# A change to a kernel

A Trainium2 kernel in Tile. Each change is traced through the code before it is run; then its result is given, and at the end why.

## The inputs

From the reference program:

~~~python
D_MODEL = 1024
BATCH = 1
SEQ = 256
DEPTH = 2
HEAD_DIM = 64
N_MOBA_HEADS = 8
N_FOX_HEADS = 8
N_ATTN_HEADS = N_MOBA_HEADS + N_FOX_HEADS
ATTN_WIDTH = N_ATTN_HEADS * HEAD_DIM
ROPE_DIMS = HEAD_DIM // 4
ROPE_THETA = 500000.0
MOBA_BLOCK = 256
MOBA_TOPK = 3
MOBA_QCHUNK = 64
FOX_QBLOCK = 128
FOX_BIAS_MEAN = 2.0
D_RNN = 1280
N_RNN_BLOCKS = 10
RNN_BLOCK_W = D_RNN // N_RNN_BLOCKS
CONV_WIDTH = 4
RG_C = 8.0
D_FF = 2816
N_EXPERTS = 8
TOP_K = 2
D_EXPERT = 3584
MOE_BLOCK = 256
N_EVEN_LAYERS = (DEPTH + 1) // 2
N_ODD_LAYERS = DEPTH // 2
NORM_EPS = 1e-6
kernel_name = "hybrid_moba_fox_rglru_moe"
~~~

The reference program's inputs, by name, type and shape:

~~~text
x: float32 [1, 256, 1024]
c: float32 [1, 1024]
w_ada: float32 [2, 1024, 6144]
b_ada: float32 [2, 6144]
norm_g: float32 [2, 4, 1024]
attn_w_in: float32 [1, 1024, 3080]
fox_b_f: float32 [1, 8]
attn_w_out: float32 [1, 1024, 1024]
ffn_w_gate: float32 [1, 1024, 2816]
ffn_w_up: float32 [1, 1024, 2816]
ffn_w_down: float32 [1, 2816, 1024]
lru_w_in: float32 [1, 1024, 2560]
lru_conv_w: float32 [1, 4, 1280]
lru_conv_b: float32 [1, 1280]
lru_w_a: float32 [1, 10, 128, 128]
lru_b_a: float32 [1, 1280]
lru_w_x: float32 [1, 10, 128, 128]
lru_b_x: float32 [1, 1280]
lru_lambda: float32 [1, 1280]
lru_w_out: float32 [1, 1280, 1024]
moe_w_router: float32 [1, 1024, 8]
moe_b_router: float32 [1, 8]
moe_w_gate: float32 [1, 8, 1024, 3584]
moe_w_up: float32 [1, 8, 1024, 3584]
moe_w_down: float32 [1, 8, 3584, 1024]
~~~

## The kernel

This version passes the check below. Parts that the changes do not touch are left out, as marked.

~~~python
from contextlib import ExitStack
import concourse.bass as bass
import concourse.tile as tile
from concourse.bass import ds
from concourse import mybir
from concourse._compat import with_exitstack
F32 = mybir.dt.float32
F32R = mybir.dt.float32r
BF16 = mybir.dt.bfloat16
U32 = mybir.dt.uint32
I32 = mybir.dt.int32
AF = mybir.ActivationFunctionType
ALU = mybir.AluOpType
AX = mybir.AxisListType
PSUM = bass.MemoryType.PSUM
P = 128
D = 1024
S = 256
KT = 8
EPS = 1e-6
NEG = -1.0e30
N_RNN = 10
N_EXP = 8
N_CH = 7
SUB = 1024
NRAW = 8
NHL = 5
SM_SPEC = [
# ... lines 29 to 33 left out
SM = {}
# ... lines 35 to 38 left out
SM_COLS = _o
CAPS = [256, 128, 128, 64, 64, 64, 64]
MOE_ORDER = [(u, c) for u in (0, 2, 3) for c in range(N_CH)]
# ... lines 42 to 45 left out
def unit_order(chunks):
    out, prev = [], None
    for u, c in chunks:
        out += [(u, c, 0), (u, c, 1)]
        if prev:
            out.append((*prev, 2))
        prev = (u, c)
    return out + [(*prev, 2)]
def dense_plan():
    def ada(layer, s):
        return [("ada", layer, s, j) for j in range(KT)]
    def mix(main, fill):
        out, nf = [], len(fill) // 2
        nm = len(main) // 2
        done = 0
        for i in range(nm):
            out += main[2 * i:2 * i + 2]
            want = min(nf, -(-(i + 1) * nf * 6 // (nm * 5)))
            while done < want:
                out += fill[2 * done:2 * done + 2]
                done += 1
        return out + fill[2 * done:]
    plan = ada(0, 1) + ada(0, 0)
    att = [("v", h, i) for h in range(2) for i in range(4)]
# ... lines 70 to 88 left out
    plan += mix(lru[:10], ada(1, 5)) + lru[10:]
    assert len(plan) % 2 == 0
    return plan
@with_exitstack
def trunk_kernel(ctx, tc, xin, cbc, sm_d, at_d, wd, wm, out, stage=9):
    nc = tc.nc
    ctx.enter_context(tc.manual_schedule())
    V, A, T, G, SY = nc.vector, nc.scalar, nc.tensor, nc.gpsimd, nc.sync
    const = ctx.enter_context(tc.tile_pool(name="const", bufs=1))
    raws = ctx.enter_context(tc.tile_pool(name="raws", bufs=NRAW))
    hl = ctx.enter_context(tc.tile_pool(name="hl", bufs=NHL))
    tmp = ctx.enter_context(tc.tile_pool(name="tmp", bufs=2))
    ps = ctx.enter_context(tc.tile_pool(name="ps", bufs=1, space=PSUM))
    def bank(tag, bufs=1, dt=F32, shape=(P, 512)):
        return ps.tile(list(shape), dt, name=tag, tag=tag, bufs=bufs)
    def wbank():
        return bank("B", 4)
    x = const.tile([P, 2, D], F32, name="x")
    sm = const.tile([P, SM_COLS], F32, name="sm")
    pd = ExitStack()
    poolD = pd.enter_context(tc.tile_pool(name="poolD", bufs=1))
    cond = poolD.tile([P, D], F32, name="cond")
    SY.dma_start(cond, cbc)
    modc = const.tile([P, 96], F32, name="modc")
    mhalf = const.tile([P, 2], F32, name="mhalf")
    G.memset(mhalf, -0.5)
    def C(name):
        o, w = SM[name]
        return sm[:, o:o + w]
    ident = C("ident")
    A.activation(cond, cond, AF.Silu)
    class Stream:
        def __init__(s, pages, kinds):
            s.pages, s.kinds = pages, kinds
            s.dma_at = 0
            s.at = 0
            s.raw = {}
            s.ready = []
            s.held = 0
        def load(s, n=NRAW):
            while s.dma_at < len(s.pages) and s.dma_at < s.at // 2 + n:
                t = raws.tile([P, 2 * SUB], F32, name="raw")
                src = s.pages[s.dma_at]()
                SY.dma_start(t, src if len(src.shape) == 2 else src.rearrange("a p c -> p (a c)"))
                s.raw[s.dma_at] = t
                s.dma_at += 1
        def step(s):
            s.load()
            kind = s.kinds[s.at]
            src = s.raw[s.at // 2][:, (s.at % 2) * SUB:(s.at % 2 + 1) * SUB]
            s.at += 1
            if kind[0] == "ada":
                _, layer, which, j = kind
                col = layer * 48 + which * 8 + j
                V.tensor_tensor_reduce(src, src, cond, 1.0, 0.0, op0=ALU.mult, op1=ALU.add,
                                       accum_out=modc[:, col:col + 1])
            elif kind[0] != "pad":
                hi = hl.tile([P, SUB], F32R, name="whi")
                lo = hl.tile([P, SUB], F32R, name="wlo")
                A.activation(hi, src, AF.Copy)
                V.tensor_tensor(lo, src, hi.bitcast(F32), op=ALU.subtract)
                s.ready.append((hi, lo, kind))
        def fill(s, cap=NHL):
            s.load()
            while s.at < len(s.kinds):
                k = s.kinds[s.at][0]
                if len(s.ready) + s.held >= cap and (k not in ("ada", "pad") or cap < NHL):
                    break
                s.step()
            s.load()
        def next(s, want=None):
            if not s.ready:
                s.fill(s.held + 1)
            hi, lo, kind = s.ready.pop(0)
            assert want is None or kind[0] == want, (kind, want)
            s.held += 1
            return hi, lo, kind
        def done(s, n=1):
            s.held -= n
            s.fill()
    plan = dense_plan()
    n_dense = wd.shape[0]
    assert n_dense == len(plan) // 2
    pages = [lambda i=i: wd[i] for i in range(n_dense)]
    kinds = list(plan)
    regs = {}
    def ranked(r, i):
        def get():
            if r not in regs:
                regs[r] = SY.value_load(regs["perm"][0:1, r:r + 1], min_val=0, max_val=N_EXP - 1)
            return wm[ds(regs[r], 1), i]
        return get
# ... lines 181 to 186 left out
    ws = Stream(pages, kinds)
    def mods(layer, which):
        o = layer * 48 + which * 8
        return modc[:, o:o + 8], C("ada_b")[:, o:o + 8]
    def norm_g(layer, i):
        o = (layer * 4 + i) * 8
        return C("norm_g")[:, o:o + 8]
    def pre_mod(layer, sc, sh, gi):
        a = const.tile([P, 8], F32, name="modA", bufs=2)
        b = const.tile([P, 8], F32, name="modB", bufs=2)
        m, bias = mods(layer, sc)
        V.scalar_tensor_tensor(a, m, 1.0, bias, op0=ALU.add, op1=ALU.add)
        V.tensor_tensor(a, a, norm_g(layer, gi), op=ALU.mult)
        m, bias = mods(layer, sh)
        V.tensor_tensor(b, m, bias, op=ALU.add)
        return a, b
    grow = const.tile([P, D], F32, name="grow")
    def gate_rows(layer, which, gi):
        g = tmp.tile([P, 8], F32, name="gcol")
        m, bias = mods(layer, which)
        V.tensor_tensor(g, m, bias, op=ALU.add)
        V.tensor_tensor(g, g, norm_g(layer, gi), op=ALU.mult)
        for h in range(2):
            b = wbank()
            for k in range(4):
                T.matmul(b[:, k * P:(k + 1) * P], g[:, h * 4 + k:h * 4 + k + 1].to_broadcast([P, P]),
                         ident, start=True, stop=True)
            A.activation(grow[:, h * 512:(h + 1) * 512], b, AF.Copy)
    def rstd(parts):
        v = tmp.tile([P, 1], F32, name="var", bufs=4)
        V.scalar_tensor_tensor(v, parts[:, 0:1], EPS, parts[:, 1:2], op0=ALU.add, op1=ALU.add)
        r = tmp.tile([P, 1], F32, name="rstd", bufs=4)
        G.tensor_tensor(r, v, mhalf[:, 0:1], op=ALU.pow)
        return r
    def sumsq(src_halves):
        parts = tmp.tile([P, 2], F32, name="parts", bufs=4)
        for h in range(2):
            sq = tmp.tile([P, 512], BF16, name="sq", bufs=1)
            A.activation(sq, src_halves[h], AF.Square, scale=1.0 / 32, accum_out=parts[:, h:h + 1])
        return parts
    def new_xs():
        return const.tile([P, 2, D], F32, name="xs", tag="xs", bufs=1)
    def pre_norm(tt, xs):
        r = rstd(sumsq([x[:, tt, :512], x[:, tt, 512:]]))
        for h in range(2):
            c = slice(h * 512, (h + 1) * 512)
            V.tensor_scalar(xs[:, tt, c], x[:, tt, c], r, None, op0=ALU.mult)
    def post_norm(tt, y):
        r = rstd(sumsq(y))
        yg = tmp.tile([P, D], F32, name="yg", bufs=1)
        for h in range(2):
            V.tensor_tensor(yg[:, h * 512:(h + 1) * 512], y[h], grow[:, h * 512:(h + 1) * 512],
                            op=ALU.mult)
        for h in range(2):
            c = slice(h * 512, (h + 1) * 512)
            V.scalar_tensor_tensor(x[:, tt, c], yg[:, c], r, x[:, tt, c], op0=ALU.mult, op1=ALU.add)
    def transposes(xs, tt, banks):
        for k in range(KT):
            T.transpose(banks[k // 2][:, (k % 2) * 256 + tt * P:(k % 2) * 256 + (tt + 1) * P],
                        xs[:, tt, k * P:(k + 1) * P], ident)
    def split(hi, lo, v32, act=False):
        if act:
            A.activation(hi, v32, AF.Copy)
        else:
            V.tensor_copy(hi, v32)
        V.tensor_tensor(lo, v32, hi.bitcast(F32), op=ALU.subtract)
    def make_hT(banks, a, b, pool, lo=True, fill=False):
        h32 = None if lo else pool.tile([P, KT, S], F32, name="h32", bufs=1)
        hi = pool.tile([P, KT, S], F32R, name="hThi", tag="hThi", bufs=1) if lo else None
        lw = pool.tile([P, KT, S], F32R, name="hTlo", tag="hTlo", bufs=1) if lo else None
        for k in range(KT):
            v32 = pool.tile([P, S], F32, name="v32", bufs=2) if lo else h32[:, k]
            A.activation(v32, banks[k // 2][:, (k % 2) * 256:(k % 2) * 256 + 256], AF.Identity,
                         scale=a[:, k:k + 1], bias=b[:, k:k + 1])
            if lo:
                split(hi[:, k], lw[:, k], v32)
            if fill and k % 2:
                ws.fill(k // 2 + 1)
        return h32, hi, lw
    def mm3(o, lh, ll, rh, rl, start, stop):
        T.matmul(o, lh, rh, start=start, stop=False)
        T.matmul(o, lh, rl, start=False, stop=False)
        T.matmul(o, ll, rh, start=False, stop=stop)
    def wstat(o, w, hi, lo):
        wh, wl, _ = w
        for k in range(KT):
            c = slice(k * P, (k + 1) * P)
            mm3(o, wh[:, c], wl[:, c], hi[:, k], lo[:, k], k == 0, k == KT - 1)
    def y_banks():
        return [[bank("y0"), bank("y1")], [bank("t", 2), bank("t", 2)]]
    def down(Y, tt, yh, yl, w, start, stop):
        for h in range(2):
            c = slice(h * 512, (h + 1) * 512)
            mm3(Y[tt][h], yh, yl, w[0][:, c], w[1][:, c], start, stop)
    def finish(Y, last, nxt):
        banks = None
        xs = new_xs() if nxt else None
        for tt in range(2):
            for i, (w, yh, yl, st) in enumerate(last):
                down(Y, tt, yh(tt), yl(tt), w, st, i == len(last) - 1)
            if tt == 1:
                ws.done(len(last))
            post_norm(tt, Y[tt])
            if nxt:
                pre_norm(tt, xs)
        if nxt:
            banks = [wbank() for _ in range(4)]
            for tt in range(2):
                transposes(xs, tt, banks)
        return banks, xs
    def store():
        SY.dma_start(out.rearrange("(t p) d -> p t d", p=P), x)
    pa = ExitStack()
    poolA = pa.enter_context(tc.tile_pool(name="poolA", bufs=1))
    qk32 = {}
    for j in range(8):
        for kind in "qk":
            qk32[kind, j] = poolA.tile([P, S], F32, name=f"{kind}32_{j}")
    vhi = poolA.tile([P, 2, D], F32R, name="vhi")
    vlo = poolA.tile([P, 2, D], F32R, name="vlo")
    id8 = poolA.tile([8, 8], F32R, name="id8")
    c8h = poolA.tile([8, S], F32R, name="c8h")
    c8l = poolA.tile([8, S], F32R, name="c8l")
    pb = ExitStack()
    poolH = pb.enter_context(tc.tile_pool(name="poolH", bufs=1))
    at = poolH.tile([P, 640], F32, name="at")
    cosT, sinT, rot = at[:, 0:256], at[:, 256:512], at[:, 512:640]
    ws.load(2)
    SY.dma_start(x, xin.rearrange("(t p) d -> p t d", p=P))
    ws.load(4)
    SY.dma_start(sm, sm_d)
    ws.load()
    xs = new_xs()
    banks = [wbank() for _ in range(4)]
    for tt in range(2):
        pre_norm(tt, xs)
        transposes(xs, tt, banks)
    wf_hi = poolH.tile([P, 64], F32R, name="wf_hi")
    wf_lo = poolH.tile([P, 64], F32R, name="wf_lo")
    split(wf_hi, wf_lo, C("wf"))
    V.tensor_copy(id8, ident[:8, :8])
    for i in range(16):
        ws.step()
    ma, mb = pre_mod(0, 1, 0, 0)
    ws.load()
    SY.dma_start(at, at_d)
    _, hi, lo = make_hT(banks, ma, mb, poolH, fill=True)
    ws.fill()
    for h in range(2):
        vb = [bank("y0"), bank("y1")] if h == 0 else [bank("t", 2), bank("t", 2)]
        for i in range(4):
            w = ws.next("v")
            for kk in range(2):
                k = 2 * i + kk
                c = slice(kk * 512, kk * 512 + 512)
                for tt in range(2):
                    t = slice(tt * P, tt * P + P)
                    mm3(vb[tt], hi[:, k, t], lo[:, k, t], w[0][:, c], w[1][:, c], k == 0, k == 7)
            ws.done()
        for tt in range(2):
            c = slice(h * 512, h * 512 + 512)
            A.activation(vhi[:, tt, c], vb[tt], AF.Copy)
            V.tensor_tensor(vlo[:, tt, c], vb[tt], vhi[:, tt, c].bitcast(F32), op=ALU.subtract)
    fb = wbank()
    for k in range(KT):
        c = slice(k * 8, k * 8 + 8)
        mm3(fb[:8, :S], wf_hi[:, c], wf_lo[:, c], hi[:, k], lo[:, k], k == 0, k == 7)
    z = poolH.tile([8, S], F32, name="fz")
    A.activation(z, fb[:8, :S], AF.Identity, bias=C("bf")[:8])
    za = poolH.tile([8, S], F32, name="fza")
    V.scalar_tensor_tensor(za, z, -1.0, z, op0=ALU.mult, op1=ALU.max)
    A.activation(za, za, AF.Exp, scale=-1.0)
    A.activation(za, za, AF.Ln, bias=1.0)
    V.scalar_tensor_tensor(z, z, 0.0, za, op0=ALU.min, op1=ALU.subtract)
    V.tensor_scalar(z, z, -8.0, None, op0=ALU.mult)
    ones8 = poolH.tile([8, S], F32, name="ones8")
    V.memset(ones8, 1.0)
    V.tensor_tensor_scan(za, ones8, z, 0.0, op0=ALU.mult, op1=ALU.add)
    split(c8h, c8l, za)
    def rope_tail(kind, j, rb):
        q32 = qk32[kind, j]
        t2 = poolH.tile([P, S], F32, name="rt2", bufs=2)
        V.tensor_tensor(t2, rb[:, :S], sinT, op=ALU.mult)
        G.tensor_tensor(q32, q32, cosT, op=ALU.mult)
        V.tensor_tensor(q32, t2, q32, op=ALU.add)
    pend = None
    for i in range(16):
        w = ws.next()
        kind, j = w[2]
        b = wbank()
        wstat(b[:, :S], w, hi, lo)
        ws.done()
        if pend:
            rb = wbank()
            T.matmul(rb[:, :S], rot, qk32[pend], start=True, stop=True)
            rope_tail(*pend, rb)
            pend = None
        A.activation(qk32[kind, j], b[:, :S], AF.Copy)
        if j < 4:
            pend = (kind, j)
    pb.close()
    pb = ExitStack()
    poolB = pb.enter_context(tc.tile_pool(name="poolB", bufs=1))
    gate_rows(0, 2, 1)
    mask = C("mask")
    pts = []
    for i in range(2):
        ph = poolB.tile([P, 512], F32R, name=f"pth{i}")
        pl = poolB.tile([P, 512], F32R, name=f"ptl{i}")
        V.memset(ph[:, 384:512].bitcast(F32), 0.0)
        V.memset(pl[:, 384:512].bitcast(F32), 0.0)
        pts.append((ph, pl))
    def halves(p):
        sp = []
        for kind in "qk":
            a = poolB.tile([P, S], F32R, name=kind + "hi", bufs=2)
            b = poolB.tile([P, S], F32R, name=kind + "lo", bufs=2)
            split(a, b, qk32[kind, p], True)
            sp += [a, b]
        return sp
    def scores(p, sp):
        qh, ql, kh, kl = sp
        mx = poolB.tile([P, 4], F32, name="mx", bufs=2)
        res = []
        for hh in range(2):
            r = slice(hh * 64, hh * 64 + 64)
            sb = wbank()
            for tt in range(2):
                t = slice(tt * P, tt * P + P)
                o = sb[:, tt * S:(tt + 1) * S]
                if p >= 4:
                    head = (p - 4) * 2 + hh
                    one = id8[:, head:head + 1].to_broadcast([8, P])
                    T.matmul(o, one, c8h, start=True, stop=False)
                    T.matmul(o, one, c8l, start=False, stop=False)
                mm3(o, qh[r, t], ql[r, t], kh[r], kl[r], p < 4, True)
            pr = poolB.tile([P, 384], F32, name="pr", bufs=4)
            V.tensor_tensor_reduce(pr[:, :P], sb[:, :P], mask[:, P:], 1.0, -3.0e38, op0=ALU.add,
                                   op1=ALU.max, accum_out=mx[:, hh * 2:hh * 2 + 1])
            V.tensor_tensor_reduce(pr[:, P:], sb[:, S:], mask, 1.0, -3.0e38, op0=ALU.add, op1=ALU.max,
                                   accum_out=mx[:, hh * 2 + 1:hh * 2 + 2])
            res.append(pr)
        V.tensor_scalar(mx, mx, -0.125, None, op0=ALU.mult)
        return res, mx
    def exps(res, mx):
        sums = poolB.tile([P, 4], F32, name="sums", bufs=2)
        for hh in range(2):
            for tt in range(2):
                c = slice(0, P) if tt == 0 else slice(P, 384)
                j = hh * 2 + tt
                A.activation(res[hh][:, c], res[hh][:, c], AF.Exp, scale=0.125, bias=mx[:, j:j + 1],
                             accum_out=sums[:, j:j + 1])
        return sums
    def norms(res, sums):
        V.reciprocal(sums, sums)
        for hh in range(2):
            for tt in range(2):
                c = slice(0, P) if tt == 0 else slice(P, 384)
                r = sums[:, hh * 2 + tt:hh * 2 + tt + 1]
                if tt:
                    V.tensor_scalar(res[hh][:, c], res[hh][:, c], r, None, op0=ALU.mult)
                else:
                    A.activation(res[hh][:, c], res[hh][:, c], AF.Copy, scale=r)
    def turn(p, res):
        for hh in range(2):
            pr = res[hh]
            b = wbank()
            T.transpose(b[:, 0:P], pr[:, P:2 * P], ident)
            T.transpose(b[:, P:2 * P], pr[:, 0:P], ident)
            T.transpose(b[:, 2 * P:3 * P], pr[:, 2 * P:3 * P], ident)
            ph, pl = pts[hh]
            A.activation(ph[:, :384], b[:, :384], AF.Copy)
            V.tensor_tensor(pl[:, :384], b[:, :384], ph[:, :384].bitcast(F32), op=ALU.subtract)
    def heads_out(p):
        b = wbank()
        c = slice(p * P, p * P + P)
        for hh in range(2):
            ph, pl = pts[hh]
            for kt in range(2):
                t = slice(kt * 256, kt * 256 + 256)
                mm3(b[:, hh * 256:hh * 256 + 256], vhi[:, kt, c], vlo[:, kt, c], ph[:, t], pl[:, t],
                    kt == 0, kt == 1)
        oh = poolB.tile([P, S], F32R, name="oh", bufs=2)
        ol = poolB.tile([P, S], F32R, name="ol", bufs=2)
        for hh in range(2):
            r = slice(hh * 64, hh * 64 + 64)
            src = b[r, hh * 256:hh * 256 + 256]
            A.activation(oh[r], src, AF.Copy)
            V.tensor_tensor(ol[r], src, oh[r].bitcast(F32), op=ALU.subtract)
        return oh, ol
    Y = y_banks()
    def o_of(t):
        return lambda tt: t[:, (1 - tt) * P:(2 - tt) * P]
    probs, outs = {}, {}
    sp = halves(0)
    for p in range(10):
        if p < 8:
            res, mx = scores(p, sp)
        if 0 <= p - 1 < 8:
            turn(p - 1, probs.pop(p - 1))
        if p < 8:
            sums = exps(res, mx)
            if p < 7:
                sp = halves(p + 1)
            norms(res, sums)
            probs[p] = res
        if 0 <= p - 2 < 7:
            w = ws.next("wo")
            oh, ol = outs.pop(p - 2)
            for tt in range(2):
                down(Y, tt, o_of(oh)(tt), o_of(ol)(tt), w, p == 2, False)
        if 0 <= p - 1 < 8:
            outs[p - 1] = heads_out(p - 1)
        if 0 <= p - 2 < 7:
            ws.done()
    w = ws.next("wo")
    oh, ol = outs.pop(7)
    ma, mb = pre_mod(0, 4, 3, 2)
    banks, _ = finish(Y, [(w, o_of(oh), o_of(ol), False)], stage > 1)
    if stage == 1:
        store()
        pb.close(); pa.close(); pd.close()
        return
    pb.close()
    pa.close()
    pa = ExitStack()
    poolH = pa.enter_context(tc.tile_pool(name="poolF", bufs=1))
    _, hi, lo = make_hT(banks, ma, mb, poolH)
    Y = y_banks()
    for c in range(6):
        n = 4 if c < 5 else 2
        bs = [wbank() for _ in range(n)]
        acts = []
        for j in range(n):
            w = ws.next("fg")
            wstat(bs[j][:, :S], w, hi, lo)
            ws.done()
        for j in range(n):
            w = ws.next("fu")
            wstat(bs[j][:, S:], w, hi, lo)
            ws.done()
            sg = poolH.tile([P, S], F32, name="sg", bufs=2)
            A.activation(sg, bs[j][:, :S], AF.Silu)
            a32 = poolH.tile([P, S], F32, name="a32", bufs=2)
            V.tensor_tensor(a32, sg, bs[j][:, S:], op=ALU.mult)
            ah = poolH.tile([P, S], F32R, name="ah", bufs=5)
            al = poolH.tile([P, S], F32R, name="al", bufs=5)
            split(ah, al, a32, True)
            acts.append((ah, al))
        def part(t):
            return lambda tt: t[:, tt * P:(tt + 1) * P]
        if c == 4:
            gate_rows(0, 5, 3)
        if c < 5:
            for j in range(n):
                w = ws.next("fd")
                for tt in range(2):
                    down(Y, tt, part(acts[j][0])(tt), part(acts[j][1])(tt), w, c == 0 and j == 0, False)
                ws.done()
        else:
            last = []
            for j in range(n):
                last.append((ws.next("fd"), part(acts[j][0]), part(acts[j][1]), False))
            ma, mb = pre_mod(1, 1, 0, 0)
            banks, _ = finish(Y, last, stage > 2)
    if stage == 2:
        store()
        pa.close(); pd.close()
        return
    pa.close()
    pa = ExitStack()
    poolR = pa.enter_context(tc.tile_pool(name="poolR", bufs=1))
    _, hi, lo = make_hT(banks, ma, mb, poolR)
    lam = C("lam")
    s8 = poolR.tile([P, N_RNN], F32, name="s8")
    s4 = poolR.tile([P, N_RNN], F32, name="s4")
    e1 = poolR.tile([P, N_RNN], F32, name="e1")
    e2 = poolR.tile([P, N_RNN], F32, name="e2")
    e3 = poolR.tile([P, N_RNN], F32, name="e3")
    msk = poolR.tile([P, N_RNN], F32, name="msk")
    V.scalar_tensor_tensor(e1, lam, -1.0, lam, op0=ALU.mult, op1=ALU.max)
    A.activation(e1, e1, AF.Exp, scale=-1.0)
    V.tensor_scalar(e2, e1, 1.0, None, op0=ALU.add)
    A.activation(s8, e2, AF.Ln)
    V.tensor_scalar(e2, e2, -1.0, None, op0=ALU.add)
    V.tensor_scalar(msk, e2, 0.0, None, op0=ALU.is_equal)
    V.tensor_tensor(e3, e2, msk, op=ALU.add)
    V.reciprocal(e3, e3)
    V.tensor_tensor(s8, s8, e1, op=ALU.mult)
    V.tensor_tensor(s8, s8, e3, op=ALU.mult)
    V.tensor_tensor(e1, e1, msk, op=ALU.mult)
    V.tensor_tensor(s8, s8, e1, op=ALU.add)
    V.tensor_scalar(e2, lam, -1.0, 0.0, op0=ALU.mult, op1=ALU.max)
    V.tensor_tensor(s8, s8, e2, op=ALU.add)
    V.tensor_scalar(s4, s8, 4.0, None, op0=ALU.mult)
    V.tensor_scalar(s8, s8, -8.0, None, op0=ALU.mult)
    conv = poolR.tile([P, N_RNN, S], F32, name="conv")
    rg = poolR.tile([P, N_RNN, S], F32, name="rg", tag="rg")
    aa = poolR.tile([P, N_RNN, S], F32, name="aa")
    ge = poolR.tile([P, N_RNN, S], F32, name="ge")
    cw, cb_ = C("conv_w"), C("conv_b")
    axw, yts = [], []
    for n in range(N_RNN):
        w = ws.next("lg")
        if n % 2 == 0:
            b = wbank()
        wstat(b[:, (n % 2) * S:(n % 2 + 1) * S], w, hi, lo)
        ws.done()
        if n % 2:
            A.activation(ge[:, n - 1:n + 1], b.rearrange("p (a b) -> p a b", a=2), AF.Gelu_apprx_tanh)
    def conv_step(n, b):
        u = b[:, :S]
        cv = conv[:, n]
        A.activation(cv, u, AF.Identity, scale=cw[:, 30 + n:31 + n], bias=cb_[:, n:n + 1])
        for j in (2, 1, 0):
            sft = 3 - j
            V.scalar_tensor_tensor(cv[:, sft:], u[:, :S - sft], cw[:, j * 10 + n:j * 10 + n + 1], cv[:, sft:],
                                   op0=ALU.mult, op1=ALU.add)
        ch = poolR.tile([P, S], F32R, name="ch", bufs=2)
        cl = poolR.tile([P, S], F32R, name="cl", bufs=2)
        split(ch, cl, cv, True)
        return ch, cl
    def gates_step(n, ch, cl):
        w = axw[n // 4]
        b = wbank()
        for g in range(2):
            c = slice((n % 4) * 256 + g * P, (n % 4) * 256 + g * P + P)
            mm3(b[:, g * S:(g + 1) * S], w[0][:, c], w[1][:, c], ch, cl, True, True)
        A.activation(rg[:, n], b[:, :S], AF.Sigmoid, bias=C("rb_a")[:, n:n + 1])
        ig = poolR.tile([P, S], F32, name="ig", bufs=2)
        A.activation(ig, b[:, S:], AF.Sigmoid, bias=C("rb_x")[:, n:n + 1])
        V.tensor_tensor(conv[:, n], conv[:, n], ig, op=ALU.mult)
        if n in (3, 7, 9):
            ws.done()
    def decay(a, z):
        for n in range(a, z):
            A.activation(aa[:, n], rg[:, n], AF.Exp, scale=s8[:, n:n + 1])
        for n in range(a, z):
            A.activation(rg[:, n], rg[:, n], AF.Tanh, scale=s4[:, n:n + 1])
        A.activation(rg[:, a:z], rg[:, a:z], AF.Sqrt)
    ys = []
    def recur(n):
        if not ys:
            ys.append(poolR.tile([P, 8, S], F32R, name="yh", tag="hThi"))
            ys.append(poolR.tile([P, 8, S], F32R, name="yl", tag="hTlo"))
        V.scalar_tensor_tensor(rg[:, n], aa[:, n], 1.0, rg[:, n], op0=ALU.add, op1=ALU.mult)
        V.tensor_tensor(rg[:, n], rg[:, n], conv[:, n], op=ALU.mult)
        V.tensor_tensor_scan(conv[:, n], aa[:, n], rg[:, n], 0.0, op0=ALU.mult, op1=ALU.add)
        V.tensor_tensor(conv[:, n], conv[:, n], ge[:, n], op=ALU.mult)
        split(ys[0][:, n % 8], ys[1][:, n % 8], conv[:, n], True)
    pend = []
    for n in range(N_RNN):
        if n in (2, 6):
            axw.append(ws.next("ax"))
        w = ws.next("lu")
        b = wbank()
        wstat(b[:, :S], w, hi, lo)
        ws.done()
        if len(pend) == 2:
            gates_step(*pend.pop(0))
        if n == 7:
            decay(0, 6)
        ch, cl = conv_step(n, b)
        pend.append((n, ch, cl))
    axw.append(ws.next("ax"))
    while pend:
        gates_step(*pend.pop(0))
    decay(6, 10)
    recur(0)
    recur(1)
    Y = y_banks()
    gate_rows(1, 2, 1)
    last = []
    for n in range(N_RNN):
        w = ws.next("lo")
        yh, yl = ys[0][:, n % 8], ys[1][:, n % 8]
        def part(t):
            return lambda tt: t[:, tt * P:(tt + 1) * P]
        if n < 8:
            for tt in range(2):
                down(Y, tt, part(yh)(tt), part(yl)(tt), w, n == 0, False)
            if n == 0:
                for q in range(2, 8):
                    recur(q)
            else:
                if n < 3:
                    recur(n + 7)
            ws.done()
        else:
            last.append((w, part(yh), part(yl), False))
    ma, mb = pre_mod(1, 4, 3, 2)
    banks, xs = finish(Y, last, stage > 3)
    if stage == 3:
        store()
        pa.close()
        pd.close()
        return
    pa.close()
    pd.close()
    pa = ExitStack()
    poolM = pa.enter_context(tc.tile_pool(name="poolM", bufs=1))
    xsp = [poolM.tile([P, 2, D], F32R, name=n, tag=n) for n in ("xhi", "xlo")]
    p1 = poolM.tile([P, 2, 8], F32, name="p1")
    wt = poolM.tile([P, 2, 8], F32, name="wt")
    iota, iota8 = C("iota"), C("iota8")
    h32 = poolM.tile([P, KT, S], F32, name="h32", tag="h32", bufs=1)
    for k in range(KT):
        src = banks[k // 2][:, (k % 2) * 256:(k % 2) * 256 + 256]
        if k % 2:
            A.activation(h32[:, k], src, AF.Identity, scale=ma[:, k:k + 1], bias=mb[:, k:k + 1])
        else:
            V.tensor_scalar(h32[:, k], src, ma[:, k:k + 1], mb[:, k:k + 1], op0=ALU.mult, op1=ALU.add)
    lb = wbank()
    wr = C("router")
    for tt in range(2):
        for k in range(KT):
            T.matmul(lb[:, tt * 8:tt * 8 + 8], h32[:, k, tt * P:(tt + 1) * P], wr[:, k * 8:k * 8 + 8],
                     start=k == 0, stop=k == KT - 1)
    for tt in range(2):
        A.activation(xsp[0][:, tt], xs[:, tt], AF.Copy)
    lg = poolM.tile([P, 2, 8], F32, name="lg")
    m8 = poolM.tile([P, 2, 8], F32, name="m8")
    ix = poolM.tile([P, 2, 8], U32, name="ix")
    ixf = poolM.tile([P, 2, 8], F32, name="ixf")
    g2 = poolM.tile([P, 2, 2], F32, name="g2")
    oh0 = poolM.tile([P, 2, 8], F32, name="oh0")
    sel = poolM.tile([P, 2, 8], F32, name="sel")
    one = poolM.tile([P, 1], F32, name="one")
    V.memset(one, 1.0)
    ones = one.to_broadcast([P, P])
    for tt in range(2):
        V.tensor_tensor(lg[:, tt], lb[:, tt * 8:tt * 8 + 8], C("router_b"), op=ALU.add)
        V.max(m8[:, tt], lg[:, tt])
        V.max_index(ix[:, tt], m8[:, tt], lg[:, tt])
    V.tensor_copy(ixf, ix)
    for tt in range(2):
        V.tensor_scalar(oh0[:, tt], iota8, ixf[:, tt, 0:1], None, op0=ALU.is_equal)
        V.tensor_scalar(wt[:, tt], iota8, ixf[:, tt, 1:2], None, op0=ALU.is_equal)
    V.tensor_tensor(sel, oh0, wt, op=ALU.add)
    rb = wbank()
    T.matmul(rb[:, 0:8], C("utri"), sel[:, 0], start=True, stop=True)
# ... lines 728 to 733 left out
    def column(t, e):
        return lambda tt: t[:, tt, e:e + 1]
    def gather(items, cols):
        pp = poolM.tile([P, 2, 256], F32R, name="pp", tag="pp", bufs=1)
# ... lines 738 to 747 left out
        for i in cols:
            if items[i][1] == 64:
                if len(res) % 2 == 0:
                    xc2 = poolM.tile([P, 2, KT, P], F32R, name="xTc", tag="xTc" if res else "h32", bufs=1)
                xc = xc2[:, len(res) % 2]
                res.append((xc[:, :, 0:64], xc[:, :, 64:128], xc))
            else:
                xh = poolM.tile([P, KT, P], F32R, name="xTh", bufs=2)
                xl = poolM.tile([P, KT, P], F32R, name="xTl", bufs=2)
                res.append((xh, xl, None))
        for k in range(KT):
            if k % 2 == 0:
                b = bank("t", 2)
            c = slice(k * P, (k + 1) * P)
            ob = b[:, (k % 2) * 256:(k % 2) * 256 + 256]
            for tt in range(2):
                T.matmul(ob, xsp[0][:, tt, c], pp[:, tt], start=tt == 0, stop=False)
                T.matmul(ob, xsp[1][:, tt, c], pp[:, tt], start=False, stop=tt == 1)
            if k % 2:
                for q in (k - 1, k):
                    v32 = poolM.tile([P, S], F32, name="v32", bufs=2)
# ... lines 769 to 773 left out
    def mm2(o, both, rh, rl, start, stop):
        if not stop:
            T.matmul(o, both, rh, start=start, stop=False)
        T.matmul(o[:64], both[:, :64], rl, start=False, stop=False)
        if stop:
            T.matmul(o, both, rh, start=False, stop=True)
    class Unit:
        def __init__(s, rank, weight, kind, base=0):
            s.rank, s.weight, s.kind, s.base = rank, weight, kind, base
            s.wide, s.packed = kind == "A", kind == "C"
            s.tiles = 2 if s.wide else 1
            s.pt = []
        def maps(s):
            for i in range(s.tiles):
                m = poolM.tile([P, 2, P], F32, name="map", tag="v32", bufs=2)
                src = C("iota2") if s.packed else iota
                for tt in range(2):
                    V.tensor_scalar(m[:, tt], src, float(s.base + i * P), s.rank(tt), op0=ALU.add,
                                    op1=ALU.is_equal)
                b = bank("t", 2)
                for tt in range(2):
                    T.transpose(b[:, tt * P:(tt + 1) * P], m[:, tt], ident)
                pt = poolM.tile([P, S], F32R, name="PT", bufs=4)
                A.activation(pt, b[:, :S], AF.Copy)
                s.pt.append(pt)
        def proj(s, ws_, banks_, kind):
            for i in range(4):
                w = ws_.next(kind)
                for t in range(s.tiles):
                    b = banks_[t]
                    xh, xl, xc = s.x[t]
                    for kk in range(2):
                        k = 2 * i + kk
                        c = slice(kk * 512, kk * 512 + 512)
                        if s.packed:
                            mm2(b, xc[:, k], w[0][:, c], w[1][:, c], k == 0, k == KT - 1)
                        else:
                            mm3(b, xh[:, k], xl[:, k], w[0][:, c], w[1][:, c], k == 0, k == KT - 1)
                ws_.done()
        def act(s, gb, ub):
            if s.packed:
                g = poolM.tile([P, 512], F32, name="sg", bufs=2)
                u = poolM.tile([P, 512], F32, name="sg", bufs=2)
# ... lines 817 to 820 left out
            for t in range(s.tiles):
                g = poolM.tile([P, 512], F32, name="sg", bufs=2)
# ... lines 823 to 826 left out
        def turn(s, a):
            if s.packed:
                b = bank("t", 2)
                for q in range(2):
                    for j in range(4):
                        T.matmul(b[:, q * 256 + j * 64:q * 256 + j * 64 + 64], a[q][:, j * P:(j + 1) * P],
                                 C("fold"), start=True, stop=True)
                v = poolM.tile([P, 256], F32, name="v32", bufs=2)
                A.activation(v, b[:, :256], AF.Silu)
                V.tensor_tensor(v, v, b[:, 256:], op=ALU.mult)
                hc = poolM.tile([P, 4, P], F32R, name="hTh", bufs=2)
                v3 = v.rearrange("p (j s) -> p j s", j=4)
                split(hc[:, :, :64], hc[:, :, 64:], v3, True)
                return [hc]
            res = []
            for t in range(s.tiles):
                b = bank("t", 2)
                for j in range(4):
                    T.transpose(b[:, j * P:(j + 1) * P], a[t][:, j * P:(j + 1) * P], ident)
                hh = poolM.tile([P, 512], F32R, name="hTh", bufs=2)
                hlo = poolM.tile([P, 512], F32R, name="hTl", bufs=2)
                A.activation(hh, b, AF.Copy)
                V.tensor_tensor(hlo, b, hh.bitcast(F32), op=ALU.subtract)
                res.append((hh, hlo))
            return res
        def down(s, ws_, hT, c):
            def piece(yb, w, t, j, first, last):
                for h in range(2):
                    q = slice(h * 512, h * 512 + 512)
                    if s.packed:
                        mm2(yb[h], hT[0][:, j], w[0][:, q], w[1][:, q], first, last)
                    else:
                        hh, hlo = hT[t]
                        sl = slice(j * P, (j + 1) * P)
                        mm3(yb[h], hh[:, sl], hlo[:, sl], w[0][:, q], w[1][:, q], first, last)
            if not s.wide:
                if c == 0:
                    s.yb = [bank("y0"), bank("y1")]
                for j in range(4):
                    w = ws_.next("d")
                    piece(s.yb, w, 0, j, c == 0 and j == 0, c == N_CH - 1 and j == 3)
                    ws_.done()
                return
            w4 = [ws_.next("d") for _ in range(4)]
            if c == 0:
                s.ya = poolM.tile([P, 2, D], F32, name="ya", tag="xhi")
            for t in range(2):
                yb = [wbank(), wbank()]
                for j in range(4):
                    piece(yb, w4[j], t, j, j == 0, j == 3)
                    if t:
                        ws_.done()
                for h in range(2):
                    q = slice(h * 512, h * 512 + 512)
                    if c == 0:
                        V.tensor_copy(s.ya[:, t, q], yb[h])
                    else:
                        V.tensor_tensor(s.ya[:, t, q], s.ya[:, t, q], yb[h], op=ALU.add)
        def result(s, t, h):
            return s.ya[:, t, h * 512:(h + 1) * 512] if s.wide else s.yb[h]
    class Moe:
        def __init__(s, stream, first):
            s.ws, s.first, s.prev, s.late = stream, first, None, []
        def chunk(s, u, c):
            gb = [wbank() for _ in range(u.tiles)]
            u.proj(s.ws, gb, "g")
            s.turn()
            ub = [wbank() for _ in range(u.tiles)]
            u.proj(s.ws, ub, "u")
            a = u.act(gb, ub)
            s.scatter()
            s.down()
            s.prev = [u, c, a, None]
        def turn(s):
            if s.prev:
                s.prev[3] = s.prev[0].turn(s.prev[2])
        def down(s):
            if s.prev is None:
                return
            u, c, _, hT = s.prev
            u.down(s.ws, hT, c)
            s.prev = None
            if c == N_CH - 1:
                s.late = [(u, t, h) for t in range(u.tiles) for h in range(2)]
        def scatter(s):
            for u, t, h in s.late:
                q = slice(h * 512, h * 512 + 512)
                yh = poolM.tile([P, 512], F32R, name="yh", bufs=1)
                yl = poolM.tile([P, 512], F32R, name="yl", tag="pp", bufs=1)
                src = u.result(t, h)
                A.activation(yh, src, AF.Copy)
                V.tensor_tensor(yl, src, yh.bitcast(F32), op=ALU.subtract)
                for tt in range(2):
                    b = bank("t", 2)
                    r = slice(tt * P, (tt + 1) * P)
                    T.matmul(b, u.pt[t][:, r], yh, start=True, stop=False)
                    T.matmul(b, u.pt[t][:, r], yl, start=False, stop=True)
                    if s.first:
                        V.tensor_scalar(acc[:, tt, q], b, u.weight(tt), None, op0=ALU.mult)
# ... lines 926 to 931 left out
        def flush(s):
            s.turn()
            s.scatter()
            s.down()
            s.scatter()
    for tt in range(2):
# ... lines 938 to 945 left out
    for tt in range(2):
        V.tensor_scalar(wt[:, tt], wt[:, tt], g2[:, tt, 1:2], None, op0=ALU.mult)
        V.scalar_tensor_tensor(wt[:, tt], oh0[:, tt], g2[:, tt, 0:1], wt[:, tt], op0=ALU.mult, op1=ALU.add)
    cnts = poolM.tile([P, 8], F32, name="cnts")
    srt = poolM.tile([P, 8], F32, name="srt")
    perm = poolM.tile([P, 8], U32, name="perm")
    permf = poolM.tile([P, 8], F32, name="permf")
    permi = poolM.tile([P, 8], I32, name="permi")
# ... lines 954 to 961 left out
    over = poolM.tile([P, 1], F32, name="over")
    overi = poolM.tile([P, 1], I32, name="overi")
# ... lines 964 to 967 left out
    ohr = poolM.tile([P, 7, 8], F32, name="ohr")
    pr = poolM.tile([P, 2, 7], F32, name="pr")
    wtr = poolM.tile([P, 2, 7], F32, name="wtr")
    jk = poolM.tile([P, 8], F32, name="jk")
    for r in range(7):
        V.tensor_scalar(ohr[:, r], iota8, permf[:, r:r + 1], None, op0=ALU.is_equal)
        for tt in range(2):
            for src, dst in ((p1, pr), (wt, wtr)):
                V.tensor_tensor_reduce(jk, src[:, tt], ohr[:, r], 1.0, 0.0, op0=ALU.mult, op1=ALU.add,
                                       accum_out=dst[:, tt, r:r + 1])
    regs["perm"] = permi
    acc = const.tile([P, 2, D], F32, name="acc", tag="xs", bufs=1)
    moe = Moe(ws, True)
    units = [unit0] + [Unit(column(pr, r), column(wtr, r), "ABBCCCC"[r]) for r in range(7)]
    def quad():
        return [(column(pr, r), 64, 0) for r in range(3, 7)]
# ... lines 984 to 1008 left out
    with tc.If(flag > 0):
        capv = poolM.tile([P, 8], F32, name="capv")
        ctr = poolM.tile([P, 1], F32, name="ctr")
        tt8 = poolM.tile([P, 8], F32, name="tt8")
# ... lines 1013 to 1016 left out
        for tt in range(2):
            V.tensor_tensor(p1[:, tt], p1[:, tt], capv, op=ALU.subtract)
        V.memset(ctr, 0.0)
        ro = poolM.tile([P, 2, 2], F32, name="ro")
        zero = poolM.tile([P, 2, 1], F32, name="zero")
        V.memset(zero, 0.0)
        xsp[:] = [poolM.tile([P, 2, D], F32R, name=n, tag=n) for n in ("xhi", "xlo")]
        for tt in range(2):
            r = rstd(sumsq([x[:, tt, :512], x[:, tt, 512:]]))
            for h in range(2):
                q = slice(h * 512, (h + 1) * 512)
                z = poolM.tile([P, 512], F32, name="sg", bufs=2)
                V.tensor_scalar(z, x[:, tt, q], r, None, op0=ALU.mult)
                split(xsp[0][:, tt, q], xsp[1][:, tt, q], z, True)
        with tc.For_i(0, N_EXP) as e:
            V.tensor_scalar(tt8, iota8, ctr, None, op0=ALU.is_equal)
            V.tensor_scalar(ctr, ctr, 1.0, None, op0=ALU.add)
            for tt in range(2):
                for q, src in ((0, p1), (1, wt)):
                    V.tensor_tensor_reduce(jk, src[:, tt], tt8, 1.0, 0.0, op0=ALU.mult, op1=ALU.add,
                                           accum_out=ro[:, tt, q:q + 1])
            un = Unit(column(ro, 0), column(ro, 1), "B")
# ... lines 1039 to 1050 left out
    for tt in range(2):
# ... lines 1052 to 1054 left out
def dense_pieces(i):
# ... lines 1056 to 1064 left out
    def ks(w, j):
        return w[:, j * P:(j + 1) * P].reshape(KT, P, P).transpose(1, 0, 2).reshape(P, SUB)
    def rows(w, j):
        return w[j * P:(j + 1) * P]
# ... lines 1069 to 1099 left out
    plan = dense_plan()
    out = np.empty((len(plan) // 2, P, 2, SUB), lin.dtype)
    for n, kind in enumerate(plan):
        out[n // 2, :, n % 2] = piece(kind)
    return out.reshape(len(plan) // 2, P, 2 * SUB)
def layout(i):
    import numpy as np
    f = np.float32
    def cols(a):
        a = np.asarray(a)
        return a.reshape(-1, P).T
    sm = np.zeros((P, SM_COLS), f)
    def put(name, v):
        o, w = SM[name]
        sm[:v.shape[0], o:o + w] = v
# ... lines 1115 to 1135 left out
    at = np.zeros((P, 640), f)
# ... lines 1137 to 1140 left out
    at[:, 0:256] = 1.0
    for hh in range(2):
        for d in range(half):
            for o, sg in ((0, -1.0), (half, 1.0)):
                r = hh * 64 + o + d
                at[r, 0:256] = cos[:, d]
                at[r, 256:512] = sin[:, d]
                src = hh * 64 + (half - o) + d
                at[src, 512 + r] = sg
    mg = i["moe_w_gate"][0].reshape(8, 4, 2, P, N_CH, 512)
    mu = i["moe_w_up"][0].reshape(8, 4, 2, P, N_CH, 512)
    md = i["moe_w_down"][0].reshape(8, N_CH, 2, 2, P, D)
    wm = np.empty((8, N_CH, 3, 2, P, 2, SUB), f)
    for n, w in enumerate((mg, mu)):
        t = w.transpose(0, 4, 1, 3, 2, 5).reshape(8, N_CH, 2, 2, P, SUB)
        wm[:, :, n] = t.transpose(0, 1, 2, 4, 3, 5)
# ... lines 1157 to 1163 left out
_INS = ["x", "c", "sm", "at", "wd", "wm"]
def kernel(**inputs):
# ... lines 1166 to 1171 left out
    for name in _INS:
        a = laid[name]
        arrays[f"in_{name}_dram"] = a
        args.append(nc.dram_tensor(f"in_{name}_dram", a.shape, mybir.dt.from_np(a.dtype),
                                   kind="ExternalInput").ap())
    args.append(nc.dram_tensor("out_0_dram", (S, D), F32, kind="ExternalOutput").ap())
# ... lines 1178 to 1182 left out
~~~

## The check

Each version is built for the chip and then run in the instruction-level simulator with its race detector on. The run must end, and the outputs must be finite and agree with the reference within bounds. A version can fail by a data race, a semaphore race, a deadlock, NaN or inf, wrong values, a read of memory that it has not written, or a refusal by the build. The simulator fills memory that was never written with NaN and refuses most reads of bytes that still belong to an earlier tile. Tile gives a tile its slot at its first write; tiles of one tag take their slots in the order in which the code first writes them, while other ready work may be reordered; a deadlock over slots is found when the kernel is built.

## Change 1, to the kernel above

~~~diff
--- before.py
+++ after.py
@@ -282,13 +282,14 @@
         banks = None
         xs = new_xs() if nxt else None
         for tt in range(2):
-            for i, (w, yh, yl, st) in enumerate(last):
-                down(Y, tt, yh(tt), yl(tt), w, st, i == len(last) - 1)
-            if tt == 1:
-                ws.done(len(last))
+            for h in range(2):
+                c = slice(h * 512, (h + 1) * 512)
+                for i, (w, yh, yl, st) in enumerate(last):
+                    mm3(Y[tt][h], yh(tt), yl(tt), w[0][:, c], w[1][:, c], st, i == len(last) - 1)
             post_norm(tt, Y[tt])
             if nxt:
                 pre_norm(tt, xs)
+        ws.done(len(last))
         if nxt:
             banks = [wbank() for _ in range(4)]
             for tt in range(2):
@@ -346,6 +347,7 @@
         for tt in range(2):
             c = slice(h * 512, h * 512 + 512)
             A.activation(vhi[:, tt, c], vb[tt], AF.Copy)
+        for tt in range(2):
             V.tensor_tensor(vlo[:, tt, c], vb[tt], vhi[:, tt, c].bitcast(F32), op=ALU.subtract)
     fb = wbank()
     for k in range(KT):
@@ -375,13 +377,13 @@
         kind, j = w[2]
         b = wbank()
         wstat(b[:, :S], w, hi, lo)
-        ws.done()
         if pend:
             rb = wbank()
             T.matmul(rb[:, :S], rot, qk32[pend], start=True, stop=True)
             rope_tail(*pend, rb)
             pend = None
         A.activation(qk32[kind, j], b[:, :S], AF.Copy)
+        ws.done()
         if j < 4:
             pend = (kind, j)
     pb.close()
@@ -472,6 +474,9 @@
             r = slice(hh * 64, hh * 64 + 64)
             src = b[r, hh * 256:hh * 256 + 256]
             A.activation(oh[r], src, AF.Copy)
+        for hh in range(2):
+            r = slice(hh * 64, hh * 64 + 64)
+            src = b[r, hh * 256:hh * 256 + 256]
             V.tensor_tensor(ol[r], src, oh[r].bitcast(F32), op=ALU.subtract)
         return oh, ol
     Y = y_banks()
@@ -484,6 +489,8 @@
             res, mx = scores(p, sp)
         if 0 <= p - 1 < 8:
             turn(p - 1, probs.pop(p - 1))
+        if p > 2:
+            ws.done()
         if p < 8:
             sums = exps(res, mx)
             if p < 7:
@@ -497,8 +504,6 @@
                 down(Y, tt, o_of(oh)(tt), o_of(ol)(tt), w, p == 2, False)
         if 0 <= p - 1 < 8:
             outs[p - 1] = heads_out(p - 1)
-        if 0 <= p - 2 < 7:
-            ws.done()
     w = ws.next("wo")
     oh, ol = outs.pop(7)
     ma, mb = pre_mod(0, 4, 3, 2)
@@ -524,7 +529,6 @@
         for j in range(n):
             w = ws.next("fu")
             wstat(bs[j][:, S:], w, hi, lo)
-            ws.done()
             sg = poolH.tile([P, S], F32, name="sg", bufs=2)
             A.activation(sg, bs[j][:, :S], AF.Silu)
             a32 = poolH.tile([P, S], F32, name="a32", bufs=2)
@@ -533,6 +537,7 @@
             al = poolH.tile([P, S], F32R, name="al", bufs=5)
             split(ah, al, a32, True)
             acts.append((ah, al))
+            ws.done()
         def part(t):
             return lambda tt: t[:, tt * P:(tt + 1) * P]
         if c == 4:
@@ -591,9 +596,9 @@
         if n % 2 == 0:
             b = wbank()
         wstat(b[:, (n % 2) * S:(n % 2 + 1) * S], w, hi, lo)
-        ws.done()
         if n % 2:
             A.activation(ge[:, n - 1:n + 1], b.rearrange("p (a b) -> p a b", a=2), AF.Gelu_apprx_tanh)
+        ws.done()
     def conv_step(n, b):
         u = b[:, :S]
         cv = conv[:, n]
@@ -641,12 +646,12 @@
         w = ws.next("lu")
         b = wbank()
         wstat(b[:, :S], w, hi, lo)
-        ws.done()
         if len(pend) == 2:
             gates_step(*pend.pop(0))
+        ch, cl = conv_step(n, b)
+        ws.done()
         if n == 7:
             decay(0, 6)
-        ch, cl = conv_step(n, b)
         pend.append((n, ch, cl))
     axw.append(ws.next("ax"))
     while pend:
~~~

### Trace

1. The hunks in order.
- `finish`: the call to `down` is replaced by loops with h outside and `last` inside. `ws.done(len(last))` moves from before `post_norm(1, ...)` to after the tt loop. Touched: Y banks y0, y1, t, t, and the `whi`/`wlo` slots.
- v section: the `vlo` subtractions get their own tt loop after both `vhi` copies.
- q/k loop: `ws.done()` moves behind the rope work and the copy to `qk32`.
- `heads_out`: both `oh` copies come first, then both `ol` subtractions.
- Attention loop: `ws.done()` moves from the end of the trip, under `0 <= p - 2 < 7`, to behind `turn`, under `p > 2`.
- FFN `fu` loop: `ws.done()` moves behind `split(ah, al, ...)` and the append.
- `lg` loop: `ws.done()` moves behind the Gelu.
- `lu` loop: `ws.done()` moves behind `gates_step` and `conv_step`, and `conv_step` now precedes `decay(0, 6)`.

2. `finish`, accumulation. With attention's `last`, there is one entry with st False. For each h the calls are matmuls with start=False, False, False, and the third carries stop=True because i == 0 == len-1. The banks were opened at p == 2 by `down(..., p == 2, False)`. With the FFN's two entries, Y[tt][0] receives i=0 (stop False) then i=1 (stop True), then Y[tt][1] the same. The old order was i=0 h=0, i=0 h=1, i=1 h=0, i=1 h=1. Each bank still sees the same products in the same order, and the two h banks are distinct. The new slice `c` is the one `down` formed. No start flag appears, so no written-bits are cleared.

3. `finish`, the slots. Could the late `done` leave a weight tile wanting a slot whose reader comes later? `step` is reached only through `next`, `fill` or `done`, and neither `post_norm` nor `pre_norm` calls one. All matmuls on the held tiles precede the new `done`. It also precedes `transposes` and, at stage 3, the later `pd.close()`, so `cond` is still open for any "ada" step. Every wait points backward in program order.

4. v section. `c = slice(h * 512, h * 512 + 512)` is set inside the first tt loop but does not depend on tt, so the second loop reads the right value. For h=1 the second loop reads vb[0] and vb[1], two `t` tiles, with `vhi[:, 0, 512:1024]` and `vhi[:, 1, 512:1024]` already written. Values are unchanged.

5. q/k loop. Trip i=0: `next` gives held 1, `wstat` issues its 24 matmuls, `pend` is None, the copy runs, then `done` gives held 0. Trip 1: `rb` is taken, the rotation matmul reads qk32 of trip 0, `rope_tail` runs, then the copy and `done`. No `next` lies between `next` and `done`. Trip 15 ends with `done` before `pb.close()` and before `gate_rows(0, 2, 1)`. Does that reader of `modc` still come after its "ada" steps? `fill` continues until len(ready)+held reaches 5 at a kind other than ada or pad. The stopping place depends only on `at`, the ready list and held, which are the same as before at this point. So the same columns have been written.

6. `heads_out`. For hh=0, r is 0:64 and src is b[0:64, 0:256]; for hh=1, r is 64:128 and src is b[64:128, 256:512]. The second loop recomputes both names, so no stale `src` is used. ScalarE and VectorE read one bank. The Trainium skill (PSUM — Partial Sum Buffer) states that two engines reading one bank and quadrant at once collide. The added order is copy 0, copy 1, subtract 0, subtract 1; subtract 0 shares the bank with copy 1, though in other quadrants (0-1 against 2-3), and subtract 1 needs the data of copy 1. Tile also serializes accesses of two engines to one bank of a tensor. The collision is closed twice.

7. Attention loop counts. `next("wo")` runs at p = 2, 3, ..., 8: seven. `done` runs for p > 2, at p = 3, ..., 9: seven. Held goes 1 at p=2, 0 after `turn` at p=3, 1 again at that trip's `next`, and so on; at p=9 it returns to 0 and no `next` runs in the loop. Could `done` at p=3 free a tile still to be read? The tile of p=2 was read by both `down` calls of trip 2, issued earlier. `next` then sees held 0, as before, so the `fill(s.held + 1)` branch has the same cap.

8. Does the delay starve `pre_mod(0, 4, 3, 2)` of its `modc` columns? The last loop `done` formerly ran at the end of p=8, now in p=9; both precede the final `next("wo")` and `pre_mod`. Trip 9 contains no reader of `modc`, and trips 3 to 8 contain none either. The stream state at `pre_mod` is identical. The middle of `dense_plan` is left out, but equality of state does not need it.

9. Raw slots and the stream's DMA. `load` issues page dma_at only below `s.at // 2 + 8`; the oldest recycled page has both halves stepped earlier. Delays move loads later, never earlier relative to steps, so `regs["perm"]` cannot be asked for sooner.

10. FFN. For c=0, n=4, each `fu` trip does next, wstat, Silu, multiply, split, append, done. `acts` holds up to four pairs against five buffers. `gate_rows(0, 5, 3)` at c=4 and `pre_mod(1, 1, 0, 0)` at c=5 follow all `fu` dones, with the same stream state. The closure `part` is untouched.

11. `lg`. At n=0 `done` follows `wstat`; at n=1 it follows the Gelu over ge[:, 0:2]. No tile is asked for in between.

12. `lu` with nested `done`. n=2: the ax tile makes held 1, lu makes 2, after `done` 1. n=5: held 2, `gates_step(3)` issues its six matmuls, then its own `done` gives 1 while lu5 is still counted; `fill` may bring ready+held to 5, and the outer `done` then gives 0 and one more step. Formerly lu5 was released first. The new order has at most as many live tiles at every point, and lu5's matmuls are already issued. n=9: `gates_step(7)` behaves the same, then the last ax is taken.

13. `conv_step` before `decay(0, 6)` at n=7. `gates_step(5)` has already written rg[:, 5]. `conv_step(7)` writes conv[:, 7] and a `ch`/`cl` pair; `decay` touches aa and rg columns 0 to 5. Disjoint. Two `ch` buffers: at n=7 pend was {5, 6}, 5 was popped and consumed, so pair 7 takes pair 5's slot with its readers earlier. `gates_step` still precedes `conv_step`, so this holds on each trip. The bank `b` of the lu product stays live through `gates_step`'s own bank, as before: two of four.

14. Weighing. The unseen bodies (`act`, `gather`, `piece`, `layout` and the rest) are not altered. Only order changes, no new operand or allocation appears. The riskiest new access is the refill in the attention loop after the carried `held`; the matching pair `0 <= p - 2 < 7` and `p > 2`, with the `down` calls issued a trip earlier, closes it. The nested `done` in the lu loop is next and closes by the issued matmuls. The forecast is that this version builds and passes.

Verdict before the run: it passes the check (chance of passing: 94 in 100).

### Result

The version passed the check.

## Why change 1 passed

A near version deadlocked:

~~~text
DeadlockException: Deadlock detected!
Tile raw_1887 (needed by I-1888, InstDMACopy from kernel.py::132) is waiting for a slot of tag 'raw' (without tag= or offset=, a tile's tag is its name) of pool 'raws' (bufs=8); all of that tag's slots are held by raw_1315, raw_1319, raw_1323, raw_1515, raw_1707, raw_1711, raw_1805, raw_1809.
Tile whi_1883 (needed by I-1885, InstActivation from kernel.py::148) is waiting for a slot of tag 'whi' (without tag= or offset=, a tile's tag is its name) of pool 'hl' (bufs=5); all of that tag's slots are held by whi_1608, whi_1703, whi_1766, whi_1801, whi_1811.
[cut]
~~~

From that version to this one:

~~~diff
--- before.py
+++ after.py
@@ -505,5 +505,4 @@
         if 0 <= p - 1 < 8:
             outs[p - 1] = heads_out(p - 1)
-    ws.done()
     w = ws.next("wo")
     oh, ol = outs.pop(7)
~~~

The place most easily broken is the release count in the attention loop. `ws.next("wo")` runs for p = 2 to 8, seven times. The moved `ws.done()` under `if p > 2:` runs for p = 3 to 9, also seven times. So `held` is 0 when the loop ends, and `fill` stops once `len(s.ready) + s.held >= cap` at 5, the value of `NHL` and of the `hl` pool's `bufs`.

The near version had one further `ws.done()` just before `w = ws.next("wo")`. That is an eighth release for seven takes: `held` becomes -1, and `fill` lets a sixth `whi`/`wlo` pair into `ready`. At the `ws.done` in `finish` it does so again, and the first of the six is then read only by matmuls written later, in the FFN's `fg` loop. The message fits: `whi_1883` waits while five `whi` tiles hold all slots of `hl`, and `raw_1887` waits behind eight held `raw` tiles. The message does not name the releasing line, but that line is all that differs between the version that deadlocked and the one that passed.

The deciding rule comes from the code and the message: releases must not exceed takes, or the stream's cap exceeds the slots. In the other moved places each `done` still follows the issued reads of its tile, and no `next` was put between.

On a chip. No chip run of this version is shown, and a pass in the simulator leaves that open.

The trace in hindsight. The forecast was right. Step 7 decided it, with seven takes against seven releases and `held` back at 0; the near version's deadlock bears this out. Step 3 is false in "`step` is reached only through `next`, `fill` or `done`": the setup also calls `ws.step()` directly, sixteen times, before the first `make_hT`. The closing of step 3 does not depend on it. Step 5's claim that trip 1 rotates the `qk32` of trip 0 rests on left-out lines of `dense_plan`, since it needs `j < 4` on trip 0. The pass settles, for the simulator, the nested releases of step 12 and the column timing of step 8.

To carry over. When a release call is moved to another trip of a loop under a new condition, count takes and releases over all trips and the code just after the loop, and check that the counter returns to its old value before the next refill. One surplus release lets the prefetcher outrun its pool.
